# Processing order of the middle experts, and the reworked schedule of the last two experts with the closing layer norm

A Trainium2 kernel in Tile, reviewed for correctness before it was run.

## The reference

~~~python
import math
import jax, jax.numpy as jnp
from jax import lax
import numpy as np
D_MODEL = 2048
BATCH = 1
SEQ = 256
DEPTH = 1
D_ATTN = D_MODEL // 2
D_LRU = D_MODEL - D_ATTN
HEAD_DIM = 64
N_HEADS = D_ATTN // HEAD_DIM
DILATED_PATTERNS = ((128, 1), (512, 4), (2048, 16))
LRU_BLOCKS = 16
LRU_BLOCK_DIM = D_LRU // LRU_BLOCKS
CONV_WIDTH = 4
RG_C = 8.0
D_PROJ = 3 * D_ATTN + 2 * D_LRU
N_GROUPS = 4
EXPERTS_PER_GROUP = 8
N_EXPERTS = N_GROUPS * EXPERTS_PER_GROUP
TOP_K = 2
D_EXPERT = 512
MOE_BLOCK = 128
ALPHA = (2.0 * DEPTH) ** 0.25
BETA = (8.0 * DEPTH) ** -0.25
LN_EPS = 1e-5
RMS_EPS = 1e-6
kernel_name = "hymba_dilated_rglru_hmoe_deepnorm"
def _layer_norm(x, g, b):
    xf = x.astype(jnp.float32)
    mu = jnp.mean(xf, axis=-1, keepdims=True)
    var = jnp.mean(jnp.square(xf - mu), axis=-1, keepdims=True)
    return ((xf - mu) * lax.rsqrt(var + LN_EPS) * g.astype(jnp.float32) + b.astype(jnp.float32)).astype(x.dtype)
def _rms_norm(x, g):
    xf = x.astype(jnp.float32)
    return xf * lax.rsqrt(jnp.mean(jnp.square(xf), axis=-1, keepdims=True) + RMS_EPS) * g.astype(jnp.float32)
def _dilated_band_attention(q, k, v, slopes, window, dilation):
    B, S, H, Dh = q.shape
    w = window // dilation
    L = S // dilation
    nb = -(-L // w)
    Lp = nb * w
    def to_sub(t):
        t = t.reshape(B, L, dilation, H, Dh).transpose(0, 2, 1, 3, 4).reshape(B * dilation, L, H, Dh)
        t = jnp.pad(t, ((0, 0), (0, Lp - L), (0, 0), (0, 0)))
        return t.reshape(B * dilation, nb, w, H, Dh)
    def with_prev(t):
        prev = jnp.pad(t[:, :-1], ((0, 0), (1, 0), (0, 0), (0, 0), (0, 0)))
        return jnp.concatenate([prev, t], axis=2)
    qb = to_sub(q)
    kk = with_prev(to_sub(k))
    vv = with_prev(to_sub(v))
    s = jnp.einsum('bnqhd,bnkhd->bnhqk', qb, kk)
    qi = jnp.arange(w)[:, None]
    ki = jnp.arange(2 * w)[None, :]
    dist = qi + w - ki
    blk = jnp.arange(nb)[:, None, None]
    valid = (dist >= 0) & (dist <= w) & (blk * w + ki - w >= 0)
    bias = -slopes[:, None, None] * (dist * dilation).astype(jnp.float32)[None]
    s = jnp.where(valid[None, :, None], s + bias[None, None], -jnp.inf)
    m = jnp.max(s, axis=-1, keepdims=True)
    p = jnp.exp(s - m)
    l = jnp.sum(p, axis=-1, keepdims=True)
    o = jnp.einsum('bnhqk,bnkhd->bnqhd', p / l, vv)
    lse = (m + jnp.log(l))[..., 0].transpose(0, 1, 3, 2)
    o = o.reshape(B, dilation, Lp, H, Dh)[:, :, :L].transpose(0, 2, 1, 3, 4).reshape(B, S, H, Dh)
    lse = lse.reshape(B, dilation, Lp, H)[:, :, :L].transpose(0, 2, 1, 3).reshape(B, S, H)
    return o, lse
def _causal_depthwise_conv(x, w, b):
    S = x.shape[1]
    xp = jnp.pad(x, ((0, 0), (CONV_WIDTH - 1, 0), (0, 0)))
    y = b
    for j in range(CONV_WIDTH):
        y = y + xp[:, j:j + S] * w[j]
    return y
def _rg_lru(x, wa, ba, wx, bx, lam):
    B, S, C = x.shape
    xb = x.reshape(B, S, LRU_BLOCKS, LRU_BLOCK_DIM)
    r = jax.nn.sigmoid(jnp.einsum('bsnd,nde->bsne', xb, wa) + ba).reshape(B, S, C)
    i = jax.nn.sigmoid(jnp.einsum('bsnd,nde->bsne', xb, wx) + bx).reshape(B, S, C)
    log_a = -RG_C * r * jax.nn.softplus(-lam)
    a = jnp.exp(log_a)
    u = jnp.sqrt(-jnp.expm1(2.0 * log_a)) * (i * x)
    def combine(c1, c2):
        a1, b1 = c1
        a2, b2 = c2
        return a1 * a2, a2 * b1 + b2
    _, h = lax.associative_scan(combine, (a, u), axis=1)
    return h
def _hybrid_mixer(x, w_in, conv_w, conv_b, lru_wa, lru_ba, lru_wx, lru_bx, lru_lambda,
                  attn_norm_g, lru_norm_g, w_out):
    B, S, _ = x.shape
    f32 = jnp.float32
    proj = jnp.einsum('bsd,de->bse', x, w_in)
    q, k, v, xr, xg = jnp.split(proj, [D_ATTN, 2 * D_ATTN, 3 * D_ATTN, 3 * D_ATTN + D_LRU], axis=-1)
    q = q.reshape(B, S, N_HEADS, HEAD_DIM).astype(f32) * (HEAD_DIM ** -0.5)
    k = k.reshape(B, S, N_HEADS, HEAD_DIM).astype(f32)
    v = v.reshape(B, S, N_HEADS, HEAD_DIM).astype(f32)
    slopes = jnp.exp2(-8.0 * jnp.arange(1, N_HEADS + 1, dtype=f32) / N_HEADS)
    outs, lses = [], []
    for window, dilation in DILATED_PATTERNS:
        o, l = _dilated_band_attention(q, k, v, slopes, window, dilation)
        outs.append(o)
        lses.append(l)
    wts = jax.nn.softmax(jnp.stack(lses), axis=0)
    attn = jnp.sum(wts[..., None] * jnp.stack(outs), axis=0).reshape(B, S, D_ATTN)
    xr = _causal_depthwise_conv(xr.astype(f32), conv_w.astype(f32), conv_b.astype(f32))
    h = _rg_lru(xr, lru_wa.astype(f32), lru_ba.astype(f32), lru_wx.astype(f32), lru_bx.astype(f32),
                lru_lambda.astype(f32))
    rec = h * jax.nn.gelu(xg.astype(f32))
    y = jnp.concatenate([_rms_norm(attn, attn_norm_g), _rms_norm(rec, lru_norm_g)], axis=-1).astype(x.dtype)
    return jnp.einsum('bse,ed->bsd', y, w_out)
def _hier_moe(x2d, grp_w, grp_b, exp_w, exp_b, w1, w3, w2):
    T, D = x2d.shape
    f32 = jnp.float32
    xf = x2d.astype(f32)
    p_grp = jax.nn.softmax(xf @ grp_w.astype(f32) + grp_b.astype(f32), axis=-1)
    g_idx = jnp.argmax(p_grp, axis=-1)
    g_gate = jnp.take_along_axis(p_grp, g_idx[:, None], axis=-1)
    e_logits = (xf @ exp_w.astype(f32) + exp_b.astype(f32)).reshape(T, N_GROUPS, EXPERTS_PER_GROUP)
    e_logits = jnp.take_along_axis(e_logits, g_idx[:, None, None], axis=1)[:, 0]
    top_v, top_i = lax.top_k(jax.nn.softmax(e_logits, axis=-1), TOP_K)
    weights = g_gate * top_v / jnp.sum(top_v, axis=-1, keepdims=True)
    e_flat = (g_idx[:, None] * EXPERTS_PER_GROUP + top_i).reshape(-1).astype(jnp.int32)
    w_flat = weights.reshape(-1).astype(x2d.dtype)
    tok_flat = jnp.repeat(jnp.arange(T, dtype=jnp.int32), TOP_K)
    order = jnp.argsort(e_flat)
    e_sorted, tok_sorted, w_sorted = e_flat[order], tok_flat[order], w_flat[order]
    counts = jnp.zeros((N_EXPERTS,), jnp.int32).at[e_flat].add(1)
    padded = (counts + MOE_BLOCK - 1) // MOE_BLOCK * MOE_BLOCK
    pad_end = jnp.cumsum(padded)
    pad_start = pad_end - padded
    start = jnp.cumsum(counts) - counts
    dest = pad_start[e_sorted] + (jnp.arange(T * TOP_K, dtype=jnp.int32) - start[e_sorted])
    P = ((T * TOP_K + MOE_BLOCK - 1) // MOE_BLOCK + N_EXPERTS) * MOE_BLOCK
    buf_tok = jnp.full((P,), T, jnp.int32).at[dest].set(tok_sorted)
    buf_w = jnp.zeros((P,), x2d.dtype).at[dest].set(w_sorted)
    n_blk = P // MOE_BLOCK
    blk_e = jnp.minimum(jnp.searchsorted(pad_end, jnp.arange(n_blk, dtype=jnp.int32) * MOE_BLOCK, side='right'),
                        N_EXPERTS - 1)
    x_pad = jnp.concatenate([x2d, jnp.zeros((1, D), x2d.dtype)], axis=0)
    xb = x_pad[buf_tok].reshape(n_blk, MOE_BLOCK, D)
    def expert_block(args):
        xblk, e = args
        return (jax.nn.silu(xblk @ w1[e]) * (xblk @ w3[e])) @ w2[e]
    yb = lax.map(expert_block, (xb, blk_e)).reshape(P, D)
    out = jnp.zeros((T + 1, D), x2d.dtype).at[buf_tok].add(yb * buf_w[:, None])
    return out[:T]
def setup_inputs(seed: int = 0) -> dict:
    key = jax.random.key(seed)
    ks = jax.random.split(key, 24)
    f32 = jnp.float32
    nrm = lambda k, shape, s: jax.random.normal(k, shape, f32) * s
    col_scale = jnp.concatenate([jnp.ones((2 * D_ATTN,), f32), jnp.full((D_ATTN,), BETA, f32),
                                 jnp.ones((2 * D_LRU,), f32)])
    a0 = jax.random.uniform(ks[8], (DEPTH, D_LRU), f32, 0.9, 0.999)
    sa = a0 ** (1.0 / RG_C)
    return {
        "x": nrm(ks[0], (BATCH, SEQ, D_MODEL), 1.0),
        "w_in": nrm(ks[1], (DEPTH, D_MODEL, D_PROJ), D_MODEL ** -0.5) * col_scale,
        "conv_w": nrm(ks[2], (DEPTH, CONV_WIDTH, D_LRU), CONV_WIDTH ** -0.5),
        "conv_b": nrm(ks[3], (DEPTH, D_LRU), 0.02),
        "lru_wa": nrm(ks[4], (DEPTH, LRU_BLOCKS, LRU_BLOCK_DIM, LRU_BLOCK_DIM), LRU_BLOCK_DIM ** -0.5),
        "lru_ba": nrm(ks[5], (DEPTH, LRU_BLOCKS, LRU_BLOCK_DIM), 0.02),
        "lru_wx": nrm(ks[6], (DEPTH, LRU_BLOCKS, LRU_BLOCK_DIM, LRU_BLOCK_DIM), LRU_BLOCK_DIM ** -0.5),
        "lru_bx": nrm(ks[7], (DEPTH, LRU_BLOCKS, LRU_BLOCK_DIM), 0.02),
        "lru_lambda": jnp.log(sa) - jnp.log1p(-sa),
        "attn_norm_g": 1.0 + nrm(ks[9], (DEPTH, D_ATTN), 0.02),
        "lru_norm_g": 1.0 + nrm(ks[10], (DEPTH, D_LRU), 0.02),
        "w_out": nrm(ks[11], (DEPTH, D_MODEL, D_MODEL), BETA * D_MODEL ** -0.5),
        "ln1_g": 1.0 + nrm(ks[12], (DEPTH, D_MODEL), 0.02),
        "ln1_b": nrm(ks[13], (DEPTH, D_MODEL), 0.02),
        "router_grp_w": nrm(ks[14], (DEPTH, D_MODEL, N_GROUPS), D_MODEL ** -0.5),
        "router_grp_b": nrm(ks[15], (DEPTH, N_GROUPS), 0.01),
        "router_exp_w": nrm(ks[16], (DEPTH, D_MODEL, N_EXPERTS), D_MODEL ** -0.5),
        "router_exp_b": nrm(ks[17], (DEPTH, N_EXPERTS), 0.01),
        "w1": nrm(ks[18], (DEPTH, N_EXPERTS, D_MODEL, D_EXPERT), D_MODEL ** -0.5),
        "w3": nrm(ks[19], (DEPTH, N_EXPERTS, D_MODEL, D_EXPERT), D_MODEL ** -0.5),
        "w2": nrm(ks[20], (DEPTH, N_EXPERTS, D_EXPERT, D_MODEL), BETA * D_EXPERT ** -0.5),
        "ln2_g": 1.0 + nrm(ks[21], (DEPTH, D_MODEL), 0.02),
        "ln2_b": nrm(ks[22], (DEPTH, D_MODEL), 0.02),
    }
def reference(x, w_in, conv_w, conv_b, lru_wa, lru_ba, lru_wx, lru_bx, lru_lambda, attn_norm_g, lru_norm_g,
              w_out, ln1_g, ln1_b, router_grp_w, router_grp_b, router_exp_w, router_exp_b, w1, w3, w2,
              ln2_g, ln2_b):
    B, S, D = x.shape
    for layer in range(DEPTH):
        mix = _hybrid_mixer(x, w_in[layer], conv_w[layer], conv_b[layer], lru_wa[layer], lru_ba[layer],
                            lru_wx[layer], lru_bx[layer], lru_lambda[layer], attn_norm_g[layer],
                            lru_norm_g[layer], w_out[layer])
        x = _layer_norm(ALPHA * x + mix, ln1_g[layer], ln1_b[layer])
        moe = _hier_moe(x.reshape(B * S, D), router_grp_w[layer], router_grp_b[layer], router_exp_w[layer],
                        router_exp_b[layer], w1[layer], w3[layer], w2[layer]).reshape(B, S, D)
        x = _layer_norm(ALPHA * x + moe, ln2_g[layer], ln2_b[layer])
    return x
_first_inputs = setup_inputs
def setup_inputs(seed=0):
    import zlib
    import numpy as np
    out = dict(_first_inputs(seed))
    spreads = {}
    factors = {'lru_ba': 8.0,
     'lru_bx': 8.0,
     'attn_norm_g': 14.765,
     'lru_norm_g': 17.893,
     'router_grp_b': 64.0,
     'router_exp_b': 8.0,
     'ln2_g': 7.673,
     'ln2_b': 7.823}
    for name, (base, spread) in spreads.items():
        noise = np.random.default_rng([zlib.crc32(name.encode()), seed]).standard_normal(out[name].shape)
        drawn = base * np.exp(spread * noise) if base else spread * noise
        out[name] = __import__('jax').numpy.asarray(drawn.astype(out[name].dtype))
    for name, factor in factors.items():
        out[name] = (out[name] * factor).astype(out[name].dtype)
    return out
_drawn_inputs = setup_inputs
def setup_inputs(seed=0):
    import zlib
    import numpy as np
    out = dict(_drawn_inputs(seed))
    spreads = {}
    factors = {'attn_norm_g': 3.445,
     'router_grp_b': 3.108,
     'ln2_g': 7.701,
     'ln2_b': 7.695,
     'lru_ba': 3.694,
     'lru_norm_g': 6.453,
     'router_exp_b': 2.787}
    for name, (base, spread) in spreads.items():
        noise = np.random.default_rng([zlib.crc32(name.encode()), seed]).standard_normal(out[name].shape)
        drawn = base * np.exp(spread * noise) if base else spread * noise
        out[name] = __import__('jax').numpy.asarray(drawn.astype(out[name].dtype))
    for name, factor in factors.items():
        out[name] = (out[name] * factor).astype(out[name].dtype)
    return out
~~~

## The kernel before

This version passed the check below.

Parts that the change does not touch are left out, as marked.

~~~python
import math
from contextlib import ExitStack
import concourse.bass as bass
import concourse.tile as tile
from concourse import mybir
from concourse.bass import ds
from concourse._compat import with_exitstack
FT = mybir.dt.float32
FR = mybir.dt.float32r
I32 = mybir.dt.int32
U32 = mybir.dt.uint32
AF = mybir.ActivationFunctionType
OP = mybir.AluOpType
AX = mybir.AxisListType
ET = mybir.EngineType
PSUM = bass.MemoryType.PSUM
S = 256
D = 2048
H = 16
NE = 32
ALPHA = 2.0 ** 0.25
LN_EPS = 1e-5
RMS_EPS = 1e-6
WHY = "the routing on the chip writes it"
C_ID, C_LT, C_IOTA, C_COL, C_TWO, C_LTT, C_EA, C_IOU, C_RHO, C_Q, C_TOK, C_IX, C_DEL, C_LOG, C_BLK = 0, 128, 256, 768, 769,\
    833, 865, 866, 898, 930, 934, 938, 940, 1324, 1708
C_N = 1836
_R = [15, 16, 17, 0, 18, 19, 1, 20, 2, 3, 4, 21, 5, 6, 7, 8, 22, 9, 10, 11, 12, 13, 14] + list(range(23, 30))
RHO = [0, 1] + [2 + r for r in _R]
TAIL = 2 + 23
def bound(i):
    return 256 if i < 2 else min(256, 512 // (RHO[i] - 1))
def constants():
    import numpy as np
    p = np.arange(128)
    c = np.zeros((128, C_N), np.float32)
    c[:, C_ID:C_ID + 128] = np.eye(128)
    c[:, C_LT:C_LT + 128] = p[:, None] < p[None, :]
    c[:, C_IOTA:C_IOTA + 512] = np.arange(512)[None]
    c[:, C_COL] = p
    c[:, C_LTT:C_LTT + 32] = np.arange(32)[None] < p[:, None]
    c[:, C_TWO:C_TWO + 64] = p[:, None] % 64 == np.arange(64)[None]
    c[:, C_EA] = (p < 2) * 600
    c[:, C_RHO:C_RHO + 32] = np.array(RHO)[None]
    c[:, C_BLK:C_BLK + 128] = p[:, None] % 32 == p[None, :] % 32
    c[:, C_Q:C_Q + 4] = p[:, None] // 32 == np.arange(4)[None]
    c[:, C_TOK:C_TOK + 4] = np.stack([4 * p, 0 * p + 1, 4 * p + 512, 0 * p + 1], axis=1)
    c[:, C_IX:C_IX + 2] = np.stack([1100 + p, 1100 + p - p // 32], axis=1)
    c[:, C_IOU:C_IOU + 32] = np.arange(32, dtype=np.uint32).view(np.float32)
    q = np.concatenate([128 + p[:, None] - p[None, :], p[:, None] - p[None, :],
                        p[:, None] - p[None, :]], axis=1)
    n = ((q >= 0) & (q <= 128)) * 1 + ((q >= 0) & (q % 4 == 0)) * 1 + ((q >= 0) & (q % 16 == 0)) * 1
    c[:, C_DEL:C_DEL + 384] = np.where(n > 0, q, 0)
    c[:, C_LOG:C_LOG + 384] = np.where(n > 0, np.log(np.maximum(n, 1)), -1e30)
    return c
class Rot:
    def __init__(self, tiles):
        self.t = tiles
        self.i = 0
    def tile(self):
        self.i += 1
        return self.t[(self.i - 1) % len(self.t)]
@with_exitstack
def hybrid_layer(ctx, tc, x, w_in, conv_w, conv_b, lru_wa, lru_ba, lru_wx, lru_bx, lru_lambda,
                 attn_norm_g, lru_norm_g, w_out, ln1_g, ln1_b, rgw, rgb, rew, reb, w1, w3, w2,
                 ln2_g, ln2_b, cst, out, stop=None):
    nc = tc.nc
    pool = ctx.enter_context(tc.tile_pool(name="sb", bufs=1))
    pp = ctx.enter_context(tc.tile_pool(name="ps", bufs=1, space=PSUM))
    def sbt(name, shape, dt=FT):
        return pool.tile(shape, dt, name=name)
    X = sbt("xres", [128, 2, D])
    def slot(i, name, dt=FT):
        return pool.tile([128, 2048], dt, name=name, tag=f"slot{i}")
# ... lines 75 to 77 left out
    bank = [pp.tile([128, 512], FT, name=f"bank{i}") for i in range(8)]
# ... lines 79 to 90 left out
    def fetch(src, q, c0):
        r = slot(4 + cnt[0] % (4 if src is win else 3), "raw")
        cnt[0] += 1
        n = 4 if cnt[0] == 1 else 1
        for i in range(n):
            j0, j1 = 4 // n * i, 4 // n * (i + 1)
            nc.sync.dma_start(r.rearrange("p (j c) -> p j c", j=4)[:, j0:j1], src[:, 4 * q + j0:4 * q + j1, c0:c0 + 512])
        return r
    first = []
    for q in range(4):
        nc.sync.dma_start(X[:, :, q * 512:q * 512 + 512], xs[:, :, q * 512:q * 512 + 512])
        first.append(fetch(win, q, 3072))
    ones = sbt("ones", [128, 128])
    nc.vector.memset(ones, 1.0)
    pst = sm[3][0:112, 0:128]
    row = 0
    for src, n in ((conv_w, 32), (conv_b, 8), (lru_ba, 8), (lru_bx, 8), (lru_lambda, 8), (attn_norm_g, 8),
                   (lru_norm_g, 8), (ln1_g, 16), (ln1_b, 16)):
        flat = bass.AP(tensor=src.tensor, offset=src.offset, ap=[[128, n], [1, 128]])
        nc.gpsimd.dma_start(pst[row:row + n, :], flat)
        row += n
    R_CW, R_CB, R_BA, R_BX, R_LAM, R_GA, R_GR, R_LG, R_LB = 0, 32, 40, 48, 56, 64, 72, 80, 96
    bdt = slot(20, "bd")
    bd = bdt.rearrange("p (g c e) -> p g c e", g=2, c=8)
    nc.gpsimd.memset(bdt, 0.0)
    for g, src in enumerate((lru_wa, lru_wx)):
        for two in range(2):
            ap = bass.AP(tensor=src.tensor, offset=src.offset + two * 4096,
                         ap=[[64, 64], [8192, 8], [1, 64]])
            nc.gpsimd.dma_start(bd[two * 64:two * 64 + 64, g, :, two * 64:two * 64 + 64], ap)
    dl = misc[:, 0:768]
    nc.gpsimd.dma_start(dl, cst[:, C_DEL:C_DEL + 768])
    scnt = [0]
    def piece(src, q, c0):
        k = scnt[0]
        scnt[0] += 1
        r = first[k] if k < 4 else fetch(src, q, c0)
        m = 3 if src is win else 2
        h, l = slot(8 + k % m, "wh", FR), slot(11 + k % m, "wl", FR)
        n = 4 if k == 0 else 1
        for i in range(n):
            e = slice(2048 // n * i, 2048 // n * (i + 1))
            nc.scalar.activation(h[:, e], r[:, e], AF.Copy)
            nc.vector.tensor_tensor(out=l[:, e], in0=r[:, e], in1=h[:, e].bitcast(FT), op=OP.subtract)
        return h.rearrange("p (j c) -> p j c", j=4), l.rearrange("p (j c) -> p j c", j=4)
    xh = [slot(0, "xh0", FR), slot(1, "xh1", FR)]
    xl = [slot(2, "xl0", FR), slot(3, "xl1", FR)]
    tb = Rot(bank[4:8])
    for jp in range(8):
        b = tb.tile().rearrange("p (j t q) -> p j t q", j=2, t=2)
# ... lines 141 to 145 left out
        o = (jp % 4) * 512
        nc.scalar.activation(xh[jp // 4][:, o:o + 512], bf, AF.Copy)
        nc.vector.tensor_tensor(out=xl[jp // 4][:, o:o + 512], in0=bf,
                                in1=xh[jp // 4][:, o:o + 512].bitcast(FT), op=OP.subtract)
    for t in range(2):
        nc.gpsimd.tensor_scalar(X[:, t, :], X[:, t, :], ALPHA, 0.0, op0=OP.mult, op1=OP.add)
    def xT(part, j):
        return part[j // 8][:, (j % 8) * 256:(j % 8) * 256 + 256]
    def pc(r, i=0):
        return par[:, r + i:r + i + 1]
    grp = Rot([(bank[0], bank[1]), (bank[2], bank[3])])
    def mm(o, l, r, start, stop):
        nc.tensor.matmul(o, lhsT=l, rhs=r, start=start, stop=stop, skip_group_check=True)
    def proj_ct(c0):
        bs = grp.tile()
        for q in range(4):
            h, l = piece(win, q, c0)
            for c in range(4):
                o = bs[c // 2][:, (c % 2) * 256:(c % 2) * 256 + 256]
                for jj in range(4):
# ... lines 166 to 169 left out
                    mm(o, lc, xT(xh, j), False, j == 15)
        return bs
    def proj_tc(c0):
        bs = grp.tile()
        for q in range(4):
            h, l = piece(win, q, c0)
            for t in range(2):
                for jj in range(4):
# ... lines 178 to 181 left out
                    mm(bs[t], a, l[:, jj, :], False, j == 15)
        return bs
    v3 = lambda t: t.rearrange("p (c s) -> p c s", s=256)
    LA, LB, LC, LD, LE, LF = (v3(slot(i, f"lru{i}")) for i in (14, 15, 16, 17, 18, 19))
    def conv(g, bs):
# ... lines 187 to 193 left out
    def lru(g):
        for gate, dst, rbias in ((0, LB, R_BA), (1, LC, R_BX)):
            for c2 in range(2):
                b = tb.tile()
# ... lines 198 to 210 left out
        nc.vector.reciprocal(LD[:, gs], LD[:, gs])
        nc.gpsimd.tensor_tensor(out=LC[:, gs], in0=LC[:, gs], in1=LA[:, gs], op=OP.mult)
        nc.vector.tensor_scalar(LE[:, gs], LD[:, gs], 2.0, -1.0, op0=OP.mult, op1=OP.add)
        nc.scalar.activation(LB[:, gs], LB[:, gs], AF.Sqrt, scale=4.0)
        nc.gpsimd.tensor_tensor(out=LC[:, gs], in0=LC[:, gs], in1=LD[:, gs], op=OP.mult)
        nc.vector.tensor_tensor(out=LB[:, gs], in0=LB[:, gs], in1=LC[:, gs], op=OP.mult)
        for c4 in range(4):
# ... lines 218 to 220 left out
    pb = tb.tile()
# ... lines 222 to 257 left out
    for c in (4, 2, 1):
        nc.gpsimd.tensor_tensor(out=LE[:, 0:c], in0=LE[:, 0:c], in1=LE[:, c:2 * c], op=OP.add)
    st = sbt("st", [128, 32])
    def rsqrt(dst, var, scale, eps, tmp, meanwhile=lambda: None):
        nc.vector.tensor_scalar(tmp[:, 0:2], var, scale, eps, op0=OP.mult, op1=OP.add)
        nc.scalar.activation(tmp[:, 2:4], tmp[:, 0:2], AF.Sqrt)
        meanwhile()
        nc.vector.reciprocal(tmp[:, 2:4], tmp[:, 2:4])
# ... lines 266 to 271 left out
    for c in range(8):
        nc.scalar.activation(rh[:, c, :], LA[:, c, :], AF.Copy, scale=pc(R_GR, c))
        nc.vector.scalar_tensor_tensor(rl_[:, c, :], LA[:, c, :], pc(R_GR, c), rh[:, c, :].bitcast(FT),
                                       op0=OP.mult, op1=OP.subtract)
    V = slot(20, "v").rearrange("p (t c) -> p t c", t=2)
    for g in range(2):
        bs = proj_tc(2048 + 512 * g)
        for t in range(2):
            nc.scalar.activation(V[:, t, g * 512:g * 512 + 512], bs[t], AF.Copy)
    for t in range(2):
        nc.tensor.matmul(ssb[:, t:t + 1], lhsT=LE[:, 0, t * 128:t * 128 + 128], rhs=ones[:, 0:1], start=True, stop=True)
    rsr = st[:, 0:2]
    rsqrt(rsr, ssb[:, 0:2], 1.0 / 1024, RMS_EPS, st[:, 2:8])
    O = slot(14, "o").rearrange("p (t c) -> p t c", t=2)
    qk = [slot(i, f"qk{i}").rearrange("p (a c s) -> p a c s", a=2, s=256) for i in (15, 18)]
# ... lines 287 to 290 left out
    def attend(h):
# ... lines 292 to 294 left out
        bias = smr.tile()[:, 0:384]
        nc.gpsimd.tensor_scalar(bias, dl[:, 0:384], -slope, 0.0, op0=OP.mult, op1=OP.add)
        nc.gpsimd.tensor_tensor(out=bias, in0=bias, in1=dl[:, 384:768], op=OP.add)
        sb = sbk.tile()
        q, k = qk[g][p0:p0 + 64, 0, c, :], qk[g][p0:p0 + 64, 1, c, :]
# ... lines 300 to 311 left out
        pT = smr.tile()[:, 0:384]
# ... lines 313 to 324 left out
    for g in range(2):
        for a in range(2):
            bs = proj_ct(a * 1024 + g * 512)
            for b in range(2):
                dst = qk[g][:, a, 2 * b:2 * b + 2, :].rearrange("p c s -> p (c s)")
                if a == 0:
                    nc.scalar.activation(dst, bs[b], AF.Copy, scale=0.125)
                else:
                    nc.scalar.activation(dst, bs[b], AF.Copy)
        for hh in range(8):
            attend(8 * g + hh)
    rsa = st[:, 8:10]
    ssa = st[:, 10:12]
    junk = slot(19, "junk")
    for t in range(2):
        nc.scalar.activation(junk[:, 0:1024], O[:, t, :], AF.Square, accum_out=ssa[:, t:t + 1])
    rsqrt(rsa, ssa, 1.0 / 1024, RMS_EPS, st[:, 12:18])
    ah, al = v3(slot(18, "ah", FR)), v3(slot(19, "al", FR))
    for c2 in range(4):
        b = sbk.tile().rearrange("p (c t q) -> p c t q", c=2, t=2)
# ... lines 345 to 348 left out
        for c1 in range(2):
            c = 2 * c2 + c1
            bf = b[:, c1].rearrange("p t q -> p (t q)")
            nc.scalar.activation(ah[:, c, :], bf, AF.Copy, scale=pc(R_GA, c))
            nc.vector.scalar_tensor_tensor(al[:, c, :], bf, pc(R_GA, c), ah[:, c, :].bitcast(FT),
                                           op0=OP.mult, op1=OP.subtract)
# ... lines 355 to 357 left out
    rb = misc[0:1, 1360:1400]
    nc.gpsimd.memset(Wr[:, :, 4:8], 0.0)
    nc.gpsimd.memset(rb[:, 4:8], -3e38)
    for dst, src in ((Wr[:, :, 0:4], rgw), (Wr[:, :, 8:40], rew)):
        nc.gpsimd.dma_start(dst, src.rearrange("l (j p) g -> p (l j) g", p=128))
    nc.gpsimd.dma_start(rb[:, 0:4], rgb)
    nc.gpsimd.dma_start(rb[:, 8:40], reb)
    nc.vector.tensor_tensor(out=gW, in0=Wr, in1=par[:, R_LG:R_LG + 16].unsqueeze(2).to_broadcast([128, 16, 40]),
                            op=OP.mult)
# ... lines 367 to 372 left out
    mm(s1b[:, 40:80], ones[0:1, :], rb, False, True)
    s1 = sbt("s1", [128, 80])
    nc.vector.tensor_copy(s1, s1b[:, 0:80])
    lgb = bank[6].rearrange("p (t e) -> p t e", t=2)
    bst = sbt("bst", [128, 2, 4, 6])
    rTs = Rot(sm)
    for part in range(2):
        base, hi, lo = (8, rh, rl_) if part == 0 else (0, ah, al)
        rs = rsr if part == 0 else rsa
        for n in range(4):
            bs = grp.tile()
# ... lines 384 to 397 left out
            if part == 1:
                for t in range(2):
                    nc.vector.bn_stats(bst[:, t, n, :], X[:, t, ns])
                rT = [rTs.tile() for _ in range(2)]
                for t in range(2):
                    b = sbk.tile()
# ... lines 404 to 482 left out
    A = sbt("asg", [128, 2, 32])
# ... lines 484 to 534 left out
    RG = ar[:, 512:640].rearrange("p (t e) -> p t e", t=2)
    sl = sbt("sl", [128, 2, 2, 32])
    RT = sm[0][0:32, :].rearrange("p (a q) -> p a q", a=4)
# ... lines 538 to 568 left out
    def exps():
        nc.scalar.activation(gs_[:, :, 0:4], gs_[:, :, 0:4], AF.Exp)
        nc.scalar.activation(wk[:, :, 0:2], wk[:, :, 0:2], AF.Exp)
        nc.scalar.activation(st[:, 28:30], st[:, 22:24], AF.Silu)
    def weights():
        nc.vector.tensor_reduce(out=gs_[:, :, 4:5], in_=gs_[:, :, 0:4], op=OP.add, axis=AX.X)
# ... lines 575 to 583 left out
    def by_slot(part):
        if part == 0:
# ... lines 586 to 596 left out
            nc.vector.tensor_copy(RT.rearrange("p a q -> p (a q)"), tr4[0:32, :])
        else:
            for t in range(2):
                for k in range(2):
# ... lines 601 to 605 left out
    def sort(b):
        q = b // 2
        hi, lo = stage[b]
        xps = [xp.tile() for _ in range(2)]
# ... lines 610 to 614 left out
        for jj, o in enumerate(xps):
            j = 2 * b + jj
            dst = xs[q][:, j % 4, :]
            if jj and b % 2:
                nc.vector.tensor_scalar(dst, o, gb[:, 0, j:j + 1], gb[:, 1, j:j + 1], op0=OP.mult, op1=OP.add)
            else:
                nc.scalar.activation(dst, o, AF.Identity, bias=gb[:, 1, j:j + 1], scale=gb[:, 0, j:j + 1])
    low(1)
# ... lines 623 to 645 left out
    sort(7)
    acc = [X[:, t, :] for t in range(2)]
    experts(ctx, tc, X, acc, ar, blk, xs, by_slot, Rs, Gs, ints, gb, lnr, w1, w3, w2, ident, iota, slot, sm, misc, bank,
            con[:, C_TWO:C_TWO + 64], bst, con, st, mv, rsqrt, ones, s1, cst, ln2_g, ln2_b, out)
def experts(ctx, tc, x1, acc, f, blk, xs, by_slot, Rs, Gs, ints, gb, lnr, w1, w3, w2, ident, iota, slot, sm, misc, bank,
            two, bst, con, st, mv, rsqrt, ones, s1, cst, ln2_g,
            ln2_b, out):
    nc = tc.nc
    ring = [slot(i, f"ring{i}") for i in (0, 1, 2, 3, 7, 10, 16, 17, 13, 15, 20, 14, 4, 5)] + [misc]
    R = {
        "oh": Rot([blk(0), blk(1)]),
        "sg": Rot([f[:, 256 * i:256 * i + 256].rearrange("p (j s) -> p j s", j=4) for i in (4, 5)]),
        "dn": Rot(bank[0:2]),
        "hp": Rot(bank[2:4]),
# ... lines 660 to 669 left out
    def ev(i):
        if i < 2:
            return i
        if i not in evs:
            evs[i] = nc.values_load(ints[0:1, i:i + 1], engines=[ET.SP], min_val=0, max_val=31,
                                    skip_runtime_bounds_check_because=WHY)
        return evs[i]
    order = []
    for i in range(NE):
# ... lines 679 to 681 left out
    homes = ring + [None]
    need = [0] * len(homes)
    for k in range(len(order)):
        homes.append(homes[k])
        need.append(k + 1)
    nxt, done = [0], [0]
    def load(k):
        i, nm, q = order[k]
        e = ev(i)
        es = slice(e, e + 1) if isinstance(e, int) else ds(e, 1)
        t = homes[k]
        src = {"1": wv1, "3": wv3, "2": wv2}[nm][:, es, q, :].rearrange("p e f -> p (e f)")
        pieces[i, nm, q] = t
        if i >= 2:
            nc.sync.dma_start(t, src, cond=n_all > RHO[i])
        else:
            nc.sync.dma_start(t, src)
    def advance(n=0):
        done[0] += n
        while nxt[0] < len(order) and need[nxt[0]] <= done[0] and homes[nxt[0]] is not None:
            load(nxt[0])
            nxt[0] += 1
    def wp(i, nm, j):
        return pieces[i, nm, j // 4][:, j % 4 * 512:j % 4 * 512 + 512]
    def place(i, k=0):
        if i == 0:
            return 32 * k
        c = 96 + 32 * k + i if i > 1 else 81
        v = nc.values_load(ints[0:1, c:c + 1], engines=[ET.Activation], min_val=0, max_val=480,
                           skip_runtime_bounds_check_because=WHY)
        return v + 32 if i == 1 and k else v
    def fetch(o, to, c=0, n=64, quarters=range(4)):
        if isinstance(o, int):
            at = slice(o + c, o + c + n)
        else:
            at = ds(nc.s_assert_within(o + c, 0, 512 - n, skip_runtime_bounds_check_because=WHY), n)
        for q in quarters:
            nc.scalar.activation(xt[:, 4 * q:4 * q + 4, to:to + n], xs[q][:, :, at], AF.Copy)
    def ahead(i):
        if i < NE:
            for k in range(2 if bound(i) > 32 else 1):
                fetch(place(i, k), i % 2 * 64 + 32 * k, 0, 32)
    def spread(to, r):
        nc.tensor.matmul(to, lhsT=ident[0:16, r:r + 1].to_broadcast([16, 128]), rhs=lnr, start=True, stop=True)
    def residual(*ns):
        for n in ns:
            ns = slice(n * 512, n * 512 + 512)
            g, b = (R["yp"].tile() for _ in range(2))
            spread(g, n)
            spread(b, 4 + n)
            for t in range(2):
                nc.vector.scalar_tensor_tensor(acc[t][:, ns], acc[t][:, ns], ALPHA, g, op0=OP.mult, op1=OP.mult)
                nc.vector.scalar_tensor_tensor(acc[t][:, ns], b, ALPHA, acc[t][:, ns], op0=OP.mult, op1=OP.add)
    def up32(i, step):
        hp = R["hp"].tile()
        for j in range(0, 16, 2):
# ... lines 738 to 742 left out
            if j % 4 == 2:
                step(2)
        return hp
    def up64(i, step):
        hp = R["hp"].tile()
        for j in range(16):
# ... lines 749 to 751 left out
            if j % 4 == 3:
                step(2)
        return hp
    def up128(i, step):
        hp = [R["hp"].tile() for _ in range(2)]
        for j in range(16):
            for k, nm in enumerate(("1", "3")):
                nc.tensor.matmul(hp[k], lhsT=xt[:, j, :], rhs=wp(i, nm, j), start=j == 0, stop=j == 15)
            if j % 4 == 3:
                step(2)
        return hp
    def turn(i, n, c):
        oh, ohT = R["oh"].tile(), ohTs[i % 2]
        for t in range(2):
            nc.vector.tensor_scalar(oh[:, t, :].rearrange("p (r s) -> p r s", s=n),
                                    iota[:, c + 1:c + 1 + n].unsqueeze(1).to_broadcast([128, 128 // n, n]),
                                    Rs[:, t, i:i + 1], Gs[:, t, i:i + 1], op0=OP.is_equal, op1=OP.mult)
        tr = R["yp"].tile().rearrange("p (j s) -> p j s", j=4)
        for t in range(2):
            nc.tensor.transpose(tr[:, t, :], oh[:, t, :], ident)
        nc.vector.tensor_copy(ohT, tr[:, 0:2, :])
    def chunk(i, n, c, step, late):
        h = 128 // n
        hp = {32: up32, 64: up64, 128: up128}[n](i, step)
        if n == 128:
            nc.scalar.activation(hs, hp[0], AF.Silu)
            nc.vector.tensor_tensor(out=hs, in0=hs, in1=hp[1], op=OP.mult)
        else:
            nc.scalar.activation(hs, hp, AF.Copy)
        for f in late[0:3]:
            f()
        turn(i, n, c)
        tr, sg = R["tr"].tile(), R["sg"].tile()
        for j in range(4):
            w = hs[:, j * 128:j * 128 + 128]
            if n == 32:
                nc.tensor.matmul(tr[:, j, 0:64], lhsT=w, rhs=two, start=True, stop=True)
            else:
                nc.tensor.transpose(tr[:, j, :], w, ident)
        if n == 128:
            nc.vector.tensor_copy(gt, tr)
        else:
            nc.scalar.activation(sg[:, :, 0:n], tr[:, :, 0:n], AF.Silu)
            nc.vector.tensor_tensor(out=gt[:, :, 0:n], in0=sg[:, :, 0:n], in1=tr[:, :, n:2 * n], op=OP.mult)
        for f in late[3:]:
            f()
        yps = [R["dn"].tile() for _ in range(4 // h)] if n < 128 else bank[0:4]
# ... lines 799 to 805 left out
        for b, yp in enumerate(yps):
            nc.scalar.activation(ys[b % 2], yp, AF.Copy)
            if n == 128:
                for f in back(i, n)[2 * b:2 * b + 2]:
                    f()
    def back(i, n=None):
# ... lines 812 to 814 left out
        def one(b, t, k):
            cp = R["yp"].tile()
            nc.tensor.matmul(cp, lhsT=ohT[n * k:n * k + n, t, :], rhs=ys[b % 2][n * k:n * k + n, :], start=True, stop=True)
            a = acc[t][:, (h * b + k) * 512:][:, 0:512]
            nc.vector.tensor_tensor(out=a, in0=cp, in1=a, op=OP.add)
        return [lambda b=b, t=t, k=k: one(b, t, k) for b in range(4 // h) for t in range(2) for k in range(h)]
    def width(i):
        return 64 if bound(i) > 32 else 32
    def count(i):
        c = 81 + i if i < 2 else 32 + i
        return nc.values_load(ints[0:1, c:c + 1], engines=[ET.PE, ET.Activation, ET.DVE, ET.SP], min_val=0, max_val=256,
                              skip_runtime_bounds_check_because=WHY)
    def expert(i, late):
        def most():
            if i:
                ahead(i + 1)
            if i:
                chunk(i, width(i), 0, advance, late)
                return
            rest = list(late)
            def step(n):
                advance(n)
# ... lines 837 to 841 left out
        def all_():
            for f in late:
                f()
            with tc.If(cv > 128):
                fetch(place(i), 0, 128, 128)
                chunk(i, 128, 128, lambda n: None, [])
            fetch(place(i), 0, 0, 128)
            chunk(i, 128, 0, advance, [])
# ... lines 850 to 852 left out
        if bound(i) <= 64:
            most()
        else:
            cv = count(i)
            k0 = nxt[0], done[0]
            with tc.If(cv > 64, preferred_fallthrough_block=False) as cmp:
                all_()
            ends = nxt[0], done[0]
            evs.clear()
            with cmp.Else():
                nxt[0], done[0] = k0
                most()
            assert ends == (nxt[0], done[0])
        evs.clear()
    advance()
    n_all = nc.values_load(ints[0:1, 80:81], min_val=2, max_val=32, skip_runtime_bounds_check_because=WHY)
    xt = slot(6, "xt").rearrange("p (j c) -> p j c", j=16)
    fetch(0, 0)
    ahead(1)
    spare = slot(18, "ring18")
    homes[:] = [spare if t is None else t for t in homes]
    advance()
    room = f[:, 1536:2048]
    for i in range(TAIL):
        if i == 0:
            expert(0, [lambda: by_slot(0), lambda: by_slot(1)] + [lambda n=n: residual(n) for n in range(4)])
            continue
        if i == 1:
            expert(1, back(0))
            continue
        k0 = nxt[0], done[0]
        with tc.If(n_all > RHO[i]) as cmp:
            expert(i, back(i - 1))
        ends = nxt[0], done[0]
        with cmp.Else():
            nxt[0], done[0] = k0
            evs.clear()
            for f in back(i - 1):
                f()
            nc.vector.memset(ohTs[i % 2], 0.0)
            ahead(i + 1)
            advance(12)
        evs.clear()
        assert ends == (nxt[0], done[0])
    gain, offset = (xs[q].rearrange("p j s -> p (j s)") for q in (0, 1))
    ynorm = [xs[q].rearrange("p j s -> p (j s)") for q in (2, 3)]
    gain4, offset4 = sm[1], room
    ov = out.rearrange("b (t p) d -> p (b t) d", p=128)
    rstd, nmean = st[:, 18:20], st[:, 30:32]
    cols = [(n, t) for n in range(4) for t in range(2)]
    def spread4(to, r):
        for n in range(4):
            b = R["yp"].tile()
            spread(b, r + n)
            nc.scalar.activation(to[:, n * 512:n * 512 + 512], b, AF.Copy)
    def scaled(n, t):
        ns = slice(n * 512, n * 512 + 512)
        nc.vector.scalar_tensor_tensor(ynorm[t][:, ns], acc[t][:, ns], nmean[:, t:t + 1], gain[:, ns], op0=OP.add,
                                       op1=OP.mult)
    def stored(n, t):
        ns = slice(n * 512, n * 512 + 512)
        a = ynorm[t][:, ns]
        nc.vector.scalar_tensor_tensor(a, a, rstd[:, t:t + 1], offset[:, ns], op0=OP.mult, op1=OP.add)
        nc.gpsimd.dma_start(ov[:, t, ns], a)
    def moments():
        for t in range(2):
            for n in range(4):
                nc.vector.bn_stats(bst[:, t, n, :], acc[t][:, n * 512:n * 512 + 512])
            nc.vector.bn_aggr(mv[:, t, :], bst[:, t])
        nc.vector.tensor_scalar(nmean, mv[:, :, 0], -1.0, None, op0=OP.mult)
        rsqrt(rstd, mv[:, :, 1], 1.0, LN_EPS, st[:, 20:26])
    def places(i, c):
        oh1, tok = R["oh"].tile(), s1[:, c:c + 6].rearrange("p (t i) -> p t i", t=2)
        nc.vector.tensor_copy(tok[:, :, 0:1], Gs[:, :, i:i + 1])
        nc.vector.tensor_copy(tok[:, :, 1:3], con[:, C_TOK:C_TOK + 4].rearrange("p (t i) -> p t i", t=2))
        for t in range(2):
            nc.vector.tensor_scalar(oh1[:, t, :].rearrange("p (r s) -> p r s", s=32),
                                    iota[:, 1:33].unsqueeze(1).to_broadcast([128, 4, 32]), Rs[:, t, i:i + 1], None,
                                    op0=OP.is_equal)
        tp = R["yp"].tile()
        for t in range(2):
            nc.tensor.matmul(tp[:, 0:3], lhsT=oh1[:, t, :], rhs=tok[:, t, :], start=t == 0, stop=t == 1)
        tw, rows = s1[:, c + 8:c + 16], s1[:, c + 16:c + 17].bitcast(U32)
        nc.vector.tensor_copy(tw[:, 0:3], tp[:, 0:3])
        nc.vector.tensor_tensor(out=tw[:, 3:5], in0=tw[:, 1:3], in1=con[:, C_IX:C_IX + 2], op=OP.mult)
        nc.vector.scalar_tensor_tensor(tw[:, 3:4], tw[:, 1:2], con[:, C_IX:C_IX + 1], tw[:, 4:5], op0=OP.add,
                                       op1=OP.subtract)
        nc.vector.tensor_copy(rows, tw[:, 3:4])
        return oh1, tw, rows
    def gather(oh1):
        ap = R["yp"].tile()
        for k in range(4):
            for t in range(2):
                nc.tensor.matmul(ap[32 * k:32 * k + 32, :], lhsT=oh1[:, t, 0:32], rhs=acc[t][:, 512 * k:512 * k + 512],
                                 start=t == 0, stop=t == 1)
        return ap
    def rows_out(z, rows):
        b6, b24, m2 = bst[:, 0, 0, :], bst[:, 1], mv[:, 0, :]
        nc.vector.bn_stats(b6, z)
        nc.vector.tensor_tensor(out=b24, in0=b6.unsqueeze(1).to_broadcast([128, 4, 6]),
                                in1=con[:, C_Q:C_Q + 4].unsqueeze(2).to_broadcast([128, 4, 6]), op=OP.mult)
        sp = R["yp"].tile()
        b24 = b24.rearrange("p n i -> p (n i)")
        nc.tensor.matmul(sp[:, 0:24], lhsT=ones, rhs=b24, start=True, stop=True)
        nc.vector.tensor_copy(b24, sp[:, 0:24])
        nc.vector.bn_aggr(m2, bst[:, 1])
        w, sd, r1 = st[:, 20:21], st[:, 21:22], st[:, 22:23]
        nc.vector.tensor_scalar(w, m2[:, 1:2], LN_EPS, None, op0=OP.add)
        nc.scalar.activation(sd, w, AF.Sqrt)
        nc.vector.tensor_scalar(m2[:, 0:1], m2[:, 0:1], -1.0, None, op0=OP.mult)
        nc.vector.scalar_tensor_tensor(z, z, m2[:, 0:1], gain4, op0=OP.add, op1=OP.mult)
        nc.vector.reciprocal(sd, sd)
        nc.vector.scalar_tensor_tensor(r1, sd, w, sd, op0=OP.mult, op1=OP.mult)
        nc.vector.tensor_scalar(r1, r1, -0.5, 1.5, op0=OP.mult, op1=OP.add)
        nc.vector.tensor_tensor(out=r1, in0=r1, in1=sd, op=OP.mult)
        nc.vector.scalar_tensor_tensor(z, z, r1, offset4, op0=OP.mult, op1=OP.add)
        nc.gpsimd.indirect_dma_start(out.rearrange("b s (k c) -> (b s k) c", c=512), bass.IndirectOffsetOnAxis(rows, 0), z,
                                     None, bounds_check=S * 4 - 1, oob_is_err=False)
    def last_two(i, late):
        j = i + 1
        ahead(j)
        spread4(gain, 8)
        nc.gpsimd.dma_start(gain4, bass.AP(tensor=ln2_g.tensor, offset=ln2_g.offset, ap=[[512, 4], [0, 32], [1, 512]]))
        nc.gpsimd.dma_start(ones, cst[:, C_BLK:C_BLK + 128])
        for fn in late:
            fn()
        moments()
        todo = list(cols)
        def step(n):
            advance(n)
            if n == 2:
                if len(todo) == 8:
                    spread4(offset, 12)
                    nc.gpsimd.dma_start(offset4, bass.AP(tensor=ln2_b.tensor, offset=ln2_b.offset,
                                                         ap=[[512, 4], [0, 32], [1, 512]]))
                for _ in range(2):
                    scaled(*todo.pop(0))
                if not todo:
                    todo.extend(cols)
            else:
                for _ in range(2):
                    stored(*todo.pop(0))
        chunk(i, 32, 0, step, [])
        evs.clear()
        steps = back(i)
        got = {}
        def first():
            oh1, _, rows = places(i, 0)
            z = gain[:, 0:512]
            nc.scalar.activation(z, gather(oh1), AF.Copy)
            rows_out(z, rows)
        def second():
            got["at"] = places(j, 32)
            nc.scalar.activation(gain[:, 1024:1536], gather(got["at"][0]), AF.Copy)
        work = [lambda: [fn() for fn in steps[:4]], lambda: [fn() for fn in steps[4:]], first, second]
        hp = up32(j, lambda n: work.pop(0)())
        nc.scalar.activation(hs, hp, AF.Copy)
        tr, sg = R["tr"].tile(), R["sg"].tile()
        for q in range(4):
            nc.tensor.matmul(tr[:, q, 0:64], lhsT=hs[:, q * 128:q * 128 + 128], rhs=two, start=True, stop=True)
        nc.scalar.activation(sg[:, :, 0:32], tr[:, :, 0:32], AF.Silu)
        nc.vector.tensor_tensor(out=gt[:, :, 0:32], in0=sg[:, :, 0:32], in1=tr[:, :, 32:64], op=OP.mult)
        oh1, tw, rows = got["at"]
        nc.scalar.activation(st[:, 28:30], tw[:, 0:2], AF.Sqrt)
        yp = R["dn"].tile()
        for q in range(4):
            for k in range(4):
                nc.tensor.matmul(yp[32 * k:32 * k + 32, :], lhsT=gt[:, q, 0:32],
                                 rhs=pieces[j, "2", q][:, k * 512:k * 512 + 512], start=q == 0, stop=q == 3)
        z = gain[:, 512:1024]
        nc.vector.scalar_tensor_tensor(z, yp, tw[:, 0:1], gain[:, 1024:1536], op0=OP.mult, op1=OP.add)
        rows_out(z, rows)
    def rest(i, late):
        if i + 2 == NE:
            last_two(i, late)
            return
        k0 = nxt[0], done[0]
        with tc.If(n_all > RHO[i + 2]) as cmp:
            expert(i, late)
            rest(i + 1, back(i))
        with cmp.Else():
            nxt[0], done[0] = k0
            evs.clear()
            last_two(i, late)
        evs.clear()
    k0 = nxt[0], done[0]
    with tc.If(n_all > RHO[TAIL + 1]) as cmp:
        rest(TAIL, back(TAIL - 1))
    with cmp.Else():
        nxt[0], done[0] = k0
        evs.clear()
        for fn in back(TAIL - 1):
            fn()
        with tc.If(n_all > RHO[TAIL]):
            expert(TAIL, [])
            for fn in back(TAIL):
                fn()
        spread4(gain, 8)
        spread4(offset, 12)
        moments()
        for c in cols:
            scaled(*c)
            stored(*c)
_INS = ["x", "w_in", "conv_w", "conv_b", "lru_wa", "lru_ba", "lru_wx", "lru_bx", "lru_lambda", "attn_norm_g",
        "lru_norm_g", "w_out", "ln1_g", "ln1_b", "router_grp_w", "router_grp_b", "router_exp_w", "router_exp_b",
        "w1", "w3", "w2", "ln2_g", "ln2_b"]
_OUTS = [((1, 256, 2048), "float32")]
def build(nc, arrays, shapes):
    args = []
    for name in _INS + ["constants"]:
        a = shapes[name]
        args.append(nc.dram_tensor(f"in_{name}_dram", a.shape, mybir.dt.from_np(a.dtype), kind="ExternalInput").ap())
    for i, (shape, dtype) in enumerate(_OUTS):
        import numpy as np
        args.append(nc.dram_tensor(f"out_{i}_dram", shape, mybir.dt.from_np(np.dtype(dtype)),
                                   kind="ExternalOutput").ap())
    with tile.TileContext(nc) as tc:
        hybrid_layer(tc, *args)
def kernel(**inputs):
    import numpy as np
    import concourse.bacc as bacc
    from concourse.bass_utils import run_bass_kernel_spmd
    nc = bacc.Bacc("TRN2", target_bir_lowering=False, num_devices=1)
    shapes = {name: np.ascontiguousarray(inputs[name]) for name in _INS}
    shapes["constants"] = constants()
    arrays = {f"in_{k}_dram": v for k, v in shapes.items()}
    build(nc, arrays, shapes)
    r = run_bass_kernel_spmd(nc, [arrays], core_ids=[0])
    return r.results[0]["out_0_dram"]
~~~

## The change

The change shortens the kernel's tail by spreading the closing work over the step callbacks of the last two experts. The previous expert's additions into `acc` and the norm's statistics are paired block by block inside the up projection of expert `i`. Gain, offset, scaling and stores then follow as work items, and the one-hot tables for both experts' rows are built together, so that the gathers and the first rows' norm run between the last expert's down matmuls. The order `_R` of the middle experts is adjusted as well.

~~~diff
--- before.py
+++ after.py
@@ -24,9 +24,9 @@
 WHY = "the routing on the chip writes it"
 C_ID, C_LT, C_IOTA, C_COL, C_TWO, C_LTT, C_EA, C_IOU, C_RHO, C_Q, C_TOK, C_IX, C_DEL, C_LOG, C_BLK = 0, 128, 256, 768, 769,\
     833, 865, 866, 898, 930, 934, 938, 940, 1324, 1708
 C_N = 1836
-_R = [15, 16, 17, 0, 18, 19, 1, 20, 2, 3, 4, 21, 5, 6, 7, 8, 22, 9, 10, 11, 12, 13, 14] + list(range(23, 30))
+_R = [15, 16, 17, 0, 18, 19, 20, 1, 21, 2, 3, 4, 5, 6, 7, 8, 22, 9, 10, 11, 12, 13, 14] + list(range(23, 30))
 RHO = [0, 1] + [2 + r for r in _R]
 TAIL = 2 + 23
 def bound(i):
     return 256 if i < 2 else min(256, 512 // (RHO[i] - 1))
@@ -899,10 +899,10 @@
     gain4, offset4 = sm[1], room
     ov = out.rearrange("b (t p) d -> p (b t) d", p=128)
     rstd, nmean = st[:, 18:20], st[:, 30:32]
     cols = [(n, t) for n in range(4) for t in range(2)]
-    def spread4(to, r):
-        for n in range(4):
+    def spreads(to, r, ns=range(4)):
+        for n in ns:
             b = R["yp"].tile()
             spread(b, r + n)
             nc.scalar.activation(to[:, n * 512:n * 512 + 512], b, AF.Copy)
     def scaled(n, t):
@@ -913,17 +913,17 @@
         ns = slice(n * 512, n * 512 + 512)
         a = ynorm[t][:, ns]
         nc.vector.scalar_tensor_tensor(a, a, rstd[:, t:t + 1], offset[:, ns], op0=OP.mult, op1=OP.add)
         nc.gpsimd.dma_start(ov[:, t, ns], a)
-    def moments():
-        for t in range(2):
-            for n in range(4):
-                nc.vector.bn_stats(bst[:, t, n, :], acc[t][:, n * 512:n * 512 + 512])
+    def moments(n, t):
+        nc.vector.bn_stats(bst[:, t, n, :], acc[t][:, n * 512:n * 512 + 512])
+    def factors():
+        for t in range(2):
             nc.vector.bn_aggr(mv[:, t, :], bst[:, t])
         nc.vector.tensor_scalar(nmean, mv[:, :, 0], -1.0, None, op0=OP.mult)
         rsqrt(rstd, mv[:, :, 1], 1.0, LN_EPS, st[:, 20:26])
-    def places(i, c):
-        oh1, tok = R["oh"].tile(), s1[:, c:c + 6].rearrange("p (t i) -> p t i", t=2)
+    def places(i, c, oh1):
+        tok = s1[:, c:c + 6].rearrange("p (t i) -> p t i", t=2)
         nc.vector.tensor_copy(tok[:, :, 0:1], Gs[:, :, i:i + 1])
         nc.vector.tensor_copy(tok[:, :, 1:3], con[:, C_TOK:C_TOK + 4].rearrange("p (t i) -> p t i", t=2))
         for t in range(2):
             nc.vector.tensor_scalar(oh1[:, t, :].rearrange("p (r s) -> p r s", s=32),
@@ -937,9 +937,9 @@
         nc.vector.tensor_tensor(out=tw[:, 3:5], in0=tw[:, 1:3], in1=con[:, C_IX:C_IX + 2], op=OP.mult)
         nc.vector.scalar_tensor_tensor(tw[:, 3:4], tw[:, 1:2], con[:, C_IX:C_IX + 1], tw[:, 4:5], op0=OP.add,
                                        op1=OP.subtract)
         nc.vector.tensor_copy(rows, tw[:, 3:4])
-        return oh1, tw, rows
+        return tw, rows
     def gather(oh1):
         ap = R["yp"].tile()
         for k in range(4):
             for t in range(2):
@@ -970,59 +970,59 @@
                                      None, bounds_check=S * 4 - 1, oob_is_err=False)
     def last_two(i, late):
         j = i + 1
         ahead(j)
-        spread4(gain, 8)
         nc.gpsimd.dma_start(gain4, bass.AP(tensor=ln2_g.tensor, offset=ln2_g.offset, ap=[[512, 4], [0, 32], [1, 512]]))
         nc.gpsimd.dma_start(ones, cst[:, C_BLK:C_BLK + 128])
-        for fn in late:
-            fn()
-        moments()
-        todo = list(cols)
+        late = list(zip(late, [(n, t) for t in range(2) for n in range(4)]))
+        ohi = R["sg"].tile().rearrange("p j s -> p (j s)").rearrange("p (t s) -> p t s", t=2)
+        got = []
+        def sums(k):
+            for fn, c in late[:k]:
+                fn()
+                moments(*c)
+            del late[:k]
+        def begun():
+            factors()
+            spreads(offset, 12)
+            nc.gpsimd.dma_start(offset4, bass.AP(tensor=ln2_b.tensor, offset=ln2_b.offset, ap=[[512, 4], [0, 32], [1, 512]]))
+        work = [lambda: sums(3), lambda: [sums(3), spreads(gain, 8, range(2))],
+                lambda: [sums(2), spreads(gain, 8, range(2, 4))], begun]
+        work += [lambda k=k: [scaled(*c) for c in cols[2 * k:2 * k + 2]] for k in range(4)]
         def step(n):
             advance(n)
-            if n == 2:
-                if len(todo) == 8:
-                    spread4(offset, 12)
-                    nc.gpsimd.dma_start(offset4, bass.AP(tensor=ln2_b.tensor, offset=ln2_b.offset,
-                                                         ap=[[512, 4], [0, 32], [1, 512]]))
-                for _ in range(2):
-                    scaled(*todo.pop(0))
-                if not todo:
-                    todo.extend(cols)
-            else:
-                for _ in range(2):
-                    stored(*todo.pop(0))
+            work.pop(0)()
         chunk(i, 32, 0, step, [])
         evs.clear()
         steps = back(i)
-        got = {}
-        def first():
-            oh1, _, rows = places(i, 0)
-            z = gain[:, 0:512]
-            nc.scalar.activation(z, gather(oh1), AF.Copy)
-            rows_out(z, rows)
-        def second():
-            got["at"] = places(j, 32)
-            nc.scalar.activation(gain[:, 1024:1536], gather(got["at"][0]), AF.Copy)
-        work = [lambda: [fn() for fn in steps[:4]], lambda: [fn() for fn in steps[4:]], first, second]
+        ohs = [ohi, R["oh"].tile()]
+        def at():
+            got.extend(places(k, 32 * (k - i), o) for k, o in zip((i, j), ohs))
+        work += [lambda: [at()] + [stored(*c) for c in cols[:4]], lambda: [stored(*c) for c in cols[4:]],
+                 lambda: [fn() for fn in steps[:4]], lambda: [fn() for fn in steps[4:]]]
         hp = up32(j, lambda n: work.pop(0)())
         nc.scalar.activation(hs, hp, AF.Copy)
         tr, sg = R["tr"].tile(), R["sg"].tile()
         for q in range(4):
             nc.tensor.matmul(tr[:, q, 0:64], lhsT=hs[:, q * 128:q * 128 + 128], rhs=two, start=True, stop=True)
         nc.scalar.activation(sg[:, :, 0:32], tr[:, :, 0:32], AF.Silu)
         nc.vector.tensor_tensor(out=gt[:, :, 0:32], in0=sg[:, :, 0:32], in1=tr[:, :, 32:64], op=OP.mult)
-        oh1, tw, rows = got["at"]
-        nc.scalar.activation(st[:, 28:30], tw[:, 0:2], AF.Sqrt)
+        (_, rows), (tw, last_rows) = got
         yp = R["dn"].tile()
         for q in range(4):
             for k in range(4):
                 nc.tensor.matmul(yp[32 * k:32 * k + 32, :], lhsT=gt[:, q, 0:32],
                                  rhs=pieces[j, "2", q][:, k * 512:k * 512 + 512], start=q == 0, stop=q == 3)
+            if q == 0:
+                z = gain[:, 0:512]
+                nc.scalar.activation(z, gather(ohs[0]), AF.Copy)
+                second = gather(ohs[1])
+                nc.scalar.activation(gain[:, 1024:1536], second, AF.Copy)
+            if q == 1:
+                rows_out(z, rows)
         z = gain[:, 512:1024]
         nc.vector.scalar_tensor_tensor(z, yp, tw[:, 0:1], gain[:, 1024:1536], op0=OP.mult, op1=OP.add)
-        rows_out(z, rows)
+        rows_out(z, last_rows)
     def rest(i, late):
         if i + 2 == NE:
             last_two(i, late)
             return
@@ -1046,11 +1046,13 @@
         with tc.If(n_all > RHO[TAIL]):
             expert(TAIL, [])
             for fn in back(TAIL):
                 fn()
-        spread4(gain, 8)
-        spread4(offset, 12)
-        moments()
+        spreads(gain, 8)
+        spreads(offset, 12)
+        for c in cols:
+            moments(*c)
+        factors()
         for c in cols:
             scaled(*c)
             stored(*c)
 _INS = ["x", "w_in", "conv_w", "conv_b", "lru_wa", "lru_ba", "lru_wx", "lru_bx", "lru_lambda", "attn_norm_g",
~~~

## The check

The check is the build for the chip, then a run in the instruction-level simulator with its race detector on. The run must end, and the outputs must be finite and agree with the reference within bounds. The ways it can end:

A. it passes
B. a data race: two accesses to the same memory (SBUF, PSUM or DRAM) that nothing orders, a PSUM bank conflict among them
C. a semaphore race: a wait that different increments can meet, or an increment or clear that is not ordered with a wait and can change what the wait sees
D. deadlock or hang: instructions wait on each other for ever, whether the build finds the cycle, the simulator stops, or the run times out
E. NaN or inf turns up in an output or on the way
F. wrong values: finite, but they differ from the reference by more than the check allows
G. a read of memory that was never written or still holds another tile's data, or an access out of bounds
H. the build refuses the kernel: no space, an operand or instruction that the hardware rules do not allow, or a check of the builder such as low-precision accumulation
I. the chip stops the program with an error

## The review, before the run

**Lifetime of `ohi` (least trusted).** `ohi = R["sg"].tile()` takes one entry of a `Rot` over two views, `for i in (4, 5)`. Three draws follow inside one call of `last_two`:
- Draw k is `ohi`.
- Draw k+1 is inside `chunk(i, 32, 0, step, [])`, at `tr, sg = R["tr"].tile(), R["sg"].tile()`.
- Draw k+2 is the same statement for expert `j`. Modulo 2 it is the view of `ohi` again.

The one-hot goes into `ohi` through `at()`, in the first step of `up32(j, ...)`. Its first reader, the `places` matmul, runs at once and is safe. Its second reader is `gather(ohs[0])`, which now sits at `if q == 0:` in the down loop. Before that comes `nc.scalar.activation(sg[:, :, 0:32], tr[:, :, 0:32], AF.Silu)`.

That write covers columns 0–31, 64–95, 128–159 and 192–223 of the 256. `gather` reads `oh1[:, t, 0:32]`, which is columns 0–31 and 128–159. Every column it needs has been replaced by Silu values.

`Rot` only hands out views of persistent storage. Tile therefore orders the write and the later read faithfully, and neither a race nor a stale-tile refusal results. `z` becomes a sum of Silu values times `acc` instead of the picked token rows. `rows` was computed earlier and is still right, so `rows_out(z, rows)` normalises garbage and scatters it to real tokens of expert `i`. Only a token that expert `j` also serves is repaired by the second scatter. The old code ran `gather(oh1)` inside `first()`, before the final `sg` draw, and used an `oh` view.

**Pairing of `late` with `moments`.** The zip assumes t outer and n inner. `back` iterates b, t, k. At width 32 (h=4) the two orders agree.

For `late = back(24)`, `RHO[24]` is 16 and the bound is 512//15 = 34, so the width is 64 and h is 2. The order is then (n,t) = (0,0),(1,0),(0,1),(1,1),(2,0),(3,0),(2,1),(3,1). `moments(2,0)` and `moments(3,0)` run at indices 2 and 3, but their additions come at indices 4 and 5. Half the statistics of token tile 0 then miss expert 24. This affects only `last_two(25, ...)`, that is, 27 active experts. The effect is a fraction of a percent on those rows.

**Whether the path runs.** `last_two` runs when `n_all > RHO[26]`, i.e. at least 27 active experts. The tail is clearly tuned for that case, but the routing data cannot be evaluated by reading. With 26 or fewer, neither fault would show.

**Checked and found safe.**
- Step counts: `up32` steps at j = 2, 6, 10, 14, four times. `work` holds eight items for `chunk`, assuming four further steps in its unseen down part as the old `todo` needed, then four for `up32(j)`.
- `_R` is still a permutation of 0..22 followed by 23..29, and `constants()` derives `C_RHO` from it.
- `late` has 8 entries at both widths, consumed as 3+3+2.
- `acc`: statistics and `scaled` come before `steps`, and both gathers come after `steps`.
- `gain`: `spreads(gain, ...)` follows `ahead(j)`, the last reader of `xs`. `z = gain[:, 0:512]` is written after all `scaled` calls.
- `s1` columns: 0–16 for `i` and 32–48 for `j`, inside 80.
- `bst`, `mv` and `st` are reused by `rows_out` after `factors()`. `stored` needs only `rstd`, in columns 18–19.
- PSUM: the `dn` group stays open on its own bank while gathers use `yp` tiles. Within each gather quadrant the start/stop pair is sequential, so the PSUM page's rule that a `first_mm` clears a whole bank × quadrant hurts no open group.
- Output order: plain stores, rows of `i`, rows of `j`, as before.
- Shapes: `ohi` flattens 4×64 contiguously into 2×128.
- Numerics: the garbage is finite and the epsilon remains, so no NaN.

A: 7%, B: 2%, C: 1%, D: 1%, E: 1%, F: 85%, G: 1%, H: 1%, I: 1%

Forecast: F

## The result

The version gave wrong values.

~~~text
output 0 (1, 256, 2048): relative error 7.109e-02 (under 2e-2 is asked for); farthest at (0, 96, 1515): -159.9680633544922 for 50.6495246887207
~~~

## The repair

A later version passed the same check. Against the failing version:

~~~diff
--- before.py
+++ after.py
@@ -908,18 +908,21 @@
     def scaled(n, t):
         ns = slice(n * 512, n * 512 + 512)
         nc.vector.scalar_tensor_tensor(ynorm[t][:, ns], acc[t][:, ns], nmean[:, t:t + 1], gain[:, ns], op0=OP.add,
                                        op1=OP.mult)
     def stored(n, t):
         ns = slice(n * 512, n * 512 + 512)
         a = ynorm[t][:, ns]
         nc.vector.scalar_tensor_tensor(a, a, rstd[:, t:t + 1], offset[:, ns], op0=OP.mult, op1=OP.add)
         nc.gpsimd.dma_start(ov[:, t, ns], a)
+    def blocks(n):
+        h = 128 // n
+        return [(h * b + k, t) for b in range(4 // h) for t in range(2) for k in range(h)]
     def moments(n, t):
         nc.vector.bn_stats(bst[:, t, n, :], acc[t][:, n * 512:n * 512 + 512])
     def factors():
         for t in range(2):
             nc.vector.bn_aggr(mv[:, t, :], bst[:, t])
         nc.vector.tensor_scalar(nmean, mv[:, :, 0], -1.0, None, op0=OP.mult)
         rsqrt(rstd, mv[:, :, 1], 1.0, LN_EPS, st[:, 20:26])
     def places(i, c, oh1):
         tok = s1[:, c:c + 6].rearrange("p (t i) -> p t i", t=2)
@@ -967,20 +970,19 @@
         nc.vector.tensor_tensor(out=r1, in0=r1, in1=sd, op=OP.mult)
         nc.vector.scalar_tensor_tensor(z, z, r1, offset4, op0=OP.mult, op1=OP.add)
         nc.gpsimd.indirect_dma_start(out.rearrange("b s (k c) -> (b s k) c", c=512), bass.IndirectOffsetOnAxis(rows, 0), z,
                                      None, bounds_check=S * 4 - 1, oob_is_err=False)
     def last_two(i, late):
         j = i + 1
         ahead(j)
         nc.gpsimd.dma_start(gain4, bass.AP(tensor=ln2_g.tensor, offset=ln2_g.offset, ap=[[512, 4], [0, 32], [1, 512]]))
         nc.gpsimd.dma_start(ones, cst[:, C_BLK:C_BLK + 128])
-        late = list(zip(late, [(n, t) for t in range(2) for n in range(4)]))
-        ohi = R["sg"].tile().rearrange("p j s -> p (j s)").rearrange("p (t s) -> p t s", t=2)
+        late = list(zip(late, blocks(width(i - 1))))
         got = []
         def sums(k):
             for fn, c in late[:k]:
                 fn()
                 moments(*c)
             del late[:k]
         def begun():
             factors()
             spreads(offset, 12)
@@ -988,19 +990,19 @@
         work = [lambda: sums(3), lambda: [sums(3), spreads(gain, 8, range(2))],
                 lambda: [sums(2), spreads(gain, 8, range(2, 4))], begun]
         work += [lambda k=k: [scaled(*c) for c in cols[2 * k:2 * k + 2]] for k in range(4)]
         def step(n):
             advance(n)
             work.pop(0)()
         chunk(i, 32, 0, step, [])
         evs.clear()
         steps = back(i)
-        ohs = [ohi, R["oh"].tile()]
+        ohs = [R["oh"].tile() for _ in range(2)]
         def at():
             got.extend(places(k, 32 * (k - i), o) for k, o in zip((i, j), ohs))
         work += [lambda: [at()] + [stored(*c) for c in cols[:4]], lambda: [stored(*c) for c in cols[4:]],
                  lambda: [fn() for fn in steps[:4]], lambda: [fn() for fn in steps[4:]]]
         hp = up32(j, lambda n: work.pop(0)())
         nc.scalar.activation(hs, hp, AF.Copy)
         tr, sg = R["tr"].tile(), R["sg"].tile()
         for q in range(4):
             nc.tensor.matmul(tr[:, q, 0:64], lhsT=hs[:, q * 128:q * 128 + 128], rhs=two, start=True, stop=True)
~~~

## Which parts matter

Each of these was run through the same check:

- only the part of the repair at lines 917 to 917 (from `def moments(n, t):`) of the failing version: gave wrong values, as before
- only the part of the repair at lines 997 to 997 (from `ohs = [ohi, R["oh"].tile()]`) of the failing version: passed the check

## Why

The fault is the lifetime of the one-hot table for expert `i` in `last_two`. `ohi = R["sg"].tile()` takes its storage from a `Rot` over two views of `f`, built with `for i in (4, 5)`. `Rot` gives out persistent views in turn and knows nothing of whether a holder still needs its view.

The draws in one call of `last_two`, in code order, are these:
- The first draw is `ohi`.
- The second is in `chunk(i, 32, 0, step, [])`, at `tr, sg = R["tr"].tile(), R["sg"].tile()`.
- The third is the same statement for expert `j`, after `up32(j, ...)`. With two views it returns the storage of `ohi`.

`at()` fills `ohi` in the first step of `up32(j, ...)`, and `places` reads it there and computes `rows` correctly. After that, `nc.scalar.activation(sg[:, :, 0:32], tr[:, :, 0:32], AF.Silu)` writes columns 0–31, 64–95, 128–159 and 192–223 of the 256. Only then does `gather(ohs[0])` run, under `if q == 0:`. It reads `oh1[:, t, 0:32]`, which is columns 0–31 and 128–159. Every column it needs now holds Silu values.

`z` is therefore a mix of `acc` rows weighted by hidden activations, not the picked tokens. `rows_out(z, rows)` normalises it and scatters it to the true rows of expert `i`. Slots without a token get a row index of 1100 or more, which `bounds_check=S * 4 - 1` drops, so only real tokens of expert `i` suffer.

Tile orders the overwrite and the later read in program order, so no race is reported. The values stay finite. The message fits: the norm scales each row by `ln2_g`, which the inputs draw near 7.673 × 7.701 ≈ 59, so -160 against 51 is of the size of a normalised value of other data, not of a rounding error.

The repair that matters is `ohs = [R["oh"].tile() for _ in range(2)]`. Applied alone, it passed. Both tables then sit in the two `oh` views. The earlier `oh` of `turn` has already been transposed into `ohT`, and in the same call nothing printed between the two draws and the gathers takes another `oh` view. The tables survive until the gathers, so this cures the fault and does not merely silence the check. Since the line acts only inside `last_two`, the run also shows that this path was taken, which needs `n_all > RHO[26]`, at least 27 active experts.

Dropping the `ohi` line follows from that and was not needed for the pass: in the passing run of line 997 alone, `ohi` was still drawn and unused.

The part at line 917 only adds `blocks`, which nothing then calls, so its failing "as before" was bound to happen. It says nothing about the pairing.

The pairing `zip(late, blocks(width(i - 1)))` repairs a second, separate defect. For `last_two(25, back(24))` the width is 64, so by `blocks(64)` the order of the additions begins (0,0),(1,0),(0,1),(1,1). The old pairing runs `moments(2,0)` and `moments(3,0)` before the additions to those blocks. This needs exactly 27 active experts. The old pairing was still present in the run that passed, so it did not cause this failure.

The evidence does not settle whether 27 or more than 27 experts were active. With 27, the second defect ran and stayed within bounds; with more, it did not run. The routing of token 96 is not shown, nor how the relative error is formed, so the count of wrong rows is open.

## On a chip

The same wrong rows would be written on a chip, silently, because the Silu write comes before the gather's read in the program and the dependencies keep that order. This rests on the code alone; no chip run is shown.

## The review in hindsight

The review named the cause and the letter. The deciding step was counting the draws of `sg` across `chunk` and the tail for `j`: "Modulo 2 it is the view of `ohi` again." It then compared the columns that the Silu writes with those that `gather` reads, and set the writer before the moved reader.

It was also right that the order of `late` differs at width 64 and that this touches only `last_two(25, ...)`. The run of line 997 alone agrees that this is not what failed.

One real flaw: "The effect is a fraction of a percent on those rows" has no printed line or number behind it. No run gives a number for that defect, so its size stays open.

It left open whether `last_two` runs at all, which code reading could not settle; the passing run of line 997 alone shows that it did.

## What to carry to other kernels

When a change moves a read of a rotating buffer later, count every draw from that rotation between the draw that handed out the view and the last read of it, including draws inside helpers such as `chunk` and draws made before the view is first written. A hand-made rotation such as `Rot` gives no complaint when a live view is handed out again: here the accesses stayed ordered and the result was finite and wrong. Compare the exact columns of the later write with those of the late read. Run a suspected second defect by itself before crediting or dismissing it; a helper definition with no caller tests nothing.
